# A change to a kernel

A Trainium2 kernel in raw Bass for eight cores. Each change is traced through the code before it is run; then its result is given, and at the end why.

## The reference

~~~python
import math
import jax, jax.numpy as jnp
from jax import lax
import numpy as np
D_MODEL = 1024
BATCH = 8
SEQ = 4096
DEPTH = 1
DEC_BATCH = 32
DEC_SEQ = 2048
PAST_LEN = 128
N_HEADS = 4
HEAD_DIM = 64
V_DIM = 2 * HEAD_DIM
ATT_WIDTH = N_HEADS * V_DIM
ROT_DIM = HEAD_DIM // 4
ROPE_THETA = 500000.0
Q_BLOCK = 128
CONV_CH = 512
CONV_K = 31
D_FF = 2816
N_BRANCH = 2
LN_EPS = 1e-5
ALPHA = (2.0 * DEPTH) ** 0.25
BETA = (8.0 * DEPTH) ** -0.25
Q_COLS = N_HEADS * 2 * HEAD_DIM
IN_COLS = 2 * Q_COLS + ATT_WIDTH + 2 * CONV_CH + N_BRANCH * D_MODEL
kernel_name = "hybrid_diffattn_conformer_gated_encoder"
def layer_norm(x, g, b):
    xf = x.astype(jnp.float32)
    mu = jnp.mean(xf, axis=-1, keepdims=True)
    var = jnp.mean(jnp.square(xf - mu), axis=-1, keepdims=True)
    y = (xf - mu) * lax.rsqrt(var + LN_EPS) * g.astype(jnp.float32) + b.astype(jnp.float32)
    return y.astype(x.dtype)
def rms_norm(x, g):
    xf = x.astype(jnp.float32)
    ms = jnp.mean(jnp.square(xf), axis=-1, keepdims=True)
    return (xf * lax.rsqrt(ms + LN_EPS) * g.astype(jnp.float32)).astype(x.dtype)
def swiglu(x, w_gate, w_up, w_down):
    return (jax.nn.silu(x @ w_gate) * (x @ w_up)) @ w_down
def rope_tables(seq, dtype):
    inv = ROPE_THETA ** (-jnp.arange(0, ROT_DIM, 2, dtype=jnp.float32) / ROT_DIM)
    ang = jnp.arange(seq, dtype=jnp.float32)[:, None] * inv[None, :]
    cos = jnp.cos(ang)[:, None, None, :].astype(dtype)
    sin = jnp.sin(ang)[:, None, None, :].astype(dtype)
    return cos, sin
def apply_rope(x, cos, sin):
    half = ROT_DIM // 2
    x1 = x[..., :half]
    x2 = x[..., half:ROT_DIM]
    xp = x[..., ROT_DIM:]
    return jnp.concatenate([x1 * cos - x2 * sin, x2 * cos + x1 * sin, xp], axis=-1)
def diff_attention(q, k, v, lam):
    B, S = q.shape[0], q.shape[1]
    nb = S // Q_BLOCK
    qb = (q * (HEAD_DIM ** -0.5)).reshape(B, nb, Q_BLOCK, N_HEADS, 2, HEAD_DIM)
    qb = qb.transpose(1, 0, 2, 3, 4, 5)
    def block(q_blk):
        s = jnp.einsum('bqhmd,bkhmd->bmhqk', q_blk, k)
        p = jax.nn.softmax(s.astype(jnp.float32), axis=-1)
        w = p[:, 0] - lam * p[:, 1]
        return jnp.einsum('bhqk,bkhe->bqhe', w.astype(v.dtype), v)
    o = lax.map(block, qb)
    return o.transpose(1, 0, 2, 3, 4).reshape(B, S, N_HEADS, V_DIM)
def conv_module(u, dw_w, dw_b, ln_g, ln_b, w_proj):
    y = lax.conv_general_dilated(
        u, dw_w.astype(u.dtype), window_strides=(1,),
        padding=[(CONV_K // 2, CONV_K // 2)],
        dimension_numbers=('NWC', 'WIO', 'NWC'),
        feature_group_count=CONV_CH) + dw_b
    y = jax.nn.silu(layer_norm(y, ln_g, ln_b))
    return y @ w_proj
def encoder_layer(x, l, p):
    lambda_init = 0.8 - 0.6 * math.exp(-0.3 * l)
    B, S, _ = x.shape
    h = swiglu(x, p['ffn1_w_gate'][l], p['ffn1_w_up'][l], p['ffn1_w_down'][l])
    x = layer_norm(ALPHA * x + 0.5 * h, p['ln1_g'][l], p['ln1_b'][l])
    z = x @ p['w_in'][l]
    c1 = Q_COLS
    c2 = 2 * Q_COLS
    c3 = c2 + ATT_WIDTH
    c4 = c3 + 2 * CONV_CH
    q, k, v, z_conv, z_gate = jnp.split(z, [c1, c2, c3, c4], axis=-1)
    cos, sin = rope_tables(S, x.dtype)
    q = apply_rope(q.reshape(B, S, N_HEADS, 2, HEAD_DIM), cos, sin)
    k = apply_rope(k.reshape(B, S, N_HEADS, 2, HEAD_DIM), cos, sin)
    v = v.reshape(B, S, N_HEADS, V_DIM)
    f32 = jnp.float32
    lam = (jnp.exp(jnp.sum(p['lambda_q1'][l].astype(f32) * p['lambda_k1'][l].astype(f32)))
           - jnp.exp(jnp.sum(p['lambda_q2'][l].astype(f32) * p['lambda_k2'][l].astype(f32)))
           + lambda_init)
    o = diff_attention(q, k, v, lam)
    o = rms_norm(o, p['subln_g'][l]) * (1.0 - lambda_init)
    a = o.reshape(B, S, ATT_WIDTH) @ p['w_att_proj'][l]
    za, zb = jnp.split(z_conv, 2, axis=-1)
    u = za * jax.nn.sigmoid(zb)
    c = conv_module(u, p['conv_dw_w'][l], p['conv_dw_b'][l],
                    p['conv_ln_g'][l], p['conv_ln_b'][l], p['w_conv_proj'][l])
    g = jax.nn.sigmoid(z_gate.reshape(B, S, N_BRANCH, D_MODEL) + p['b_gate'][l])
    m = g[:, :, 0] * a + g[:, :, 1] * c
    x = layer_norm(ALPHA * x + m @ p['w_out'][l], p['ln2_g'][l], p['ln2_b'][l])
    h = swiglu(x, p['ffn2_w_gate'][l], p['ffn2_w_up'][l], p['ffn2_w_down'][l])
    x = layer_norm(ALPHA * x + 0.5 * h, p['ln3_g'][l], p['ln3_b'][l])
    return x
def encoder_stack(x, p):
    for l in range(DEPTH):
        x = encoder_layer(x, l, p)
    return x
def setup_inputs(seed: int = 0) -> dict:
    key = jax.random.key(seed)
    ks = jax.random.split(key, 32)
    f32 = jnp.float32
    def nrm(k, shape, scale):
        return jax.random.normal(k, shape, f32) * scale
    L = DEPTH
    d = {}
    d['x_prompt'] = nrm(ks[0], (BATCH, SEQ, D_MODEL), 1.0)
    d['x_sample'] = nrm(ks[1], (DEC_BATCH, DEC_SEQ, D_MODEL), 1.0)
    d['ffn1_w_gate'] = nrm(ks[2], (L, D_MODEL, D_FF), D_MODEL ** -0.5)
    d['ffn1_w_up'] = nrm(ks[3], (L, D_MODEL, D_FF), D_MODEL ** -0.5)
    d['ffn1_w_down'] = nrm(ks[4], (L, D_FF, D_MODEL), BETA * D_FF ** -0.5)
    d['ln1_g'] = 1.0 + nrm(ks[5], (L, D_MODEL), 0.02)
    d['ln1_b'] = nrm(ks[6], (L, D_MODEL), 0.02)
    d['w_in'] = nrm(ks[7], (L, D_MODEL, IN_COLS), D_MODEL ** -0.5)
    d['b_gate'] = nrm(ks[8], (L, N_BRANCH, D_MODEL), 0.1)
    d['lambda_q1'] = nrm(ks[9], (L, HEAD_DIM), 0.1)
    d['lambda_k1'] = nrm(ks[10], (L, HEAD_DIM), 0.1)
    d['lambda_q2'] = nrm(ks[11], (L, HEAD_DIM), 0.1)
    d['lambda_k2'] = nrm(ks[12], (L, HEAD_DIM), 0.1)
    d['subln_g'] = 1.0 + nrm(ks[13], (L, V_DIM), 0.02)
    d['w_att_proj'] = nrm(ks[14], (L, ATT_WIDTH, D_MODEL), BETA * ATT_WIDTH ** -0.5)
    d['conv_dw_w'] = nrm(ks[15], (L, CONV_K, 1, CONV_CH), CONV_K ** -0.5)
    d['conv_dw_b'] = nrm(ks[16], (L, CONV_CH), 0.02)
    d['conv_ln_g'] = 1.0 + nrm(ks[17], (L, CONV_CH), 0.02)
    d['conv_ln_b'] = nrm(ks[18], (L, CONV_CH), 0.02)
    d['w_conv_proj'] = nrm(ks[19], (L, CONV_CH, D_MODEL), BETA * CONV_CH ** -0.5)
    d['w_out'] = nrm(ks[20], (L, D_MODEL, D_MODEL), BETA * D_MODEL ** -0.5)
    d['ln2_g'] = 1.0 + nrm(ks[21], (L, D_MODEL), 0.02)
    d['ln2_b'] = nrm(ks[22], (L, D_MODEL), 0.02)
    d['ffn2_w_gate'] = nrm(ks[23], (L, D_MODEL, D_FF), D_MODEL ** -0.5)
    d['ffn2_w_up'] = nrm(ks[24], (L, D_MODEL, D_FF), D_MODEL ** -0.5)
    d['ffn2_w_down'] = nrm(ks[25], (L, D_FF, D_MODEL), BETA * D_FF ** -0.5)
    d['ln3_g'] = 1.0 + nrm(ks[26], (L, D_MODEL), 0.02)
    d['ln3_b'] = nrm(ks[27], (L, D_MODEL), 0.02)
    return d
def reference(x_prompt, x_sample, ffn1_w_gate, ffn1_w_up, ffn1_w_down, ln1_g, ln1_b,
              w_in, b_gate, lambda_q1, lambda_k1, lambda_q2, lambda_k2, subln_g,
              w_att_proj, conv_dw_w, conv_dw_b, conv_ln_g, conv_ln_b, w_conv_proj,
              w_out, ln2_g, ln2_b, ffn2_w_gate, ffn2_w_up, ffn2_w_down, ln3_g, ln3_b):
    p = dict(ffn1_w_gate=ffn1_w_gate, ffn1_w_up=ffn1_w_up, ffn1_w_down=ffn1_w_down,
             ln1_g=ln1_g, ln1_b=ln1_b, w_in=w_in, b_gate=b_gate,
             lambda_q1=lambda_q1, lambda_k1=lambda_k1, lambda_q2=lambda_q2, lambda_k2=lambda_k2,
             subln_g=subln_g, w_att_proj=w_att_proj, conv_dw_w=conv_dw_w, conv_dw_b=conv_dw_b,
             conv_ln_g=conv_ln_g, conv_ln_b=conv_ln_b, w_conv_proj=w_conv_proj, w_out=w_out,
             ln2_g=ln2_g, ln2_b=ln2_b, ffn2_w_gate=ffn2_w_gate, ffn2_w_up=ffn2_w_up,
             ffn2_w_down=ffn2_w_down, ln3_g=ln3_g, ln3_b=ln3_b)
    y_prompt = encoder_stack(x_prompt, p)
    y_sample = encoder_stack(x_sample, p)
    return (y_prompt, y_sample)
~~~

## The kernel

This version passes the check below. Parts that the changes do not touch are left out, as marked.

~~~python
import math
from contextlib import ExitStack
import numpy as np
import concourse.bass as bass
import concourse.mybir as mybir
from concourse.bass_utils import run_bass_kernel_spmd
F32 = mybir.dt.float32
BF16 = mybir.dt.bfloat16
AF = mybir.ActivationFunctionType
ALU = mybir.AluOpType
D = 1024
FF = 2816
NFC = FF // 128
NDC = D // 128
ALPHA = 2.0 ** 0.25
EPS = 1e-5
LAMBDA_INIT = 0.8 - 0.6 * math.exp(-0.3 * 0)
CONV_K = 31
NCORES = 8
MAXT = 32
class Sem:
    __slots__ = ("h", "cnt")
    def __init__(self, h):
        self.h = h
        self.cnt = 0
class Tile:
    __slots__ = ("w", "r", "dsem", "name", "psum")
    def __init__(self, name="", psum=False):
        self.w = {}
        self.r = {}
        self.dsem = None
        self.name = name
        self.psum = psum
class Eng:
    def __init__(self, h, sem, name, is_pe=False):
        self.h = h
        self.sem = sem
        self.name = name
        self.is_pe = is_pe
        self.waited = {}
class K:
    def __init__(self, nc, es):
        self.nc = nc
        self.es = es
# ... lines 45 to 54 left out
    def _mksem(self, name):
        s = Sem(self.es.enter_context(self.nc.semaphore(name)))
        self.allsems.append(s)
        return s
    def dsem(self, kind):
        fl = self.freesems.setdefault(kind, [])
        if fl:
            s = fl.pop()
        else:
            self.nsem += 1
            s = self._mksem("s_%s%d" % (kind, self.nsem))
        self.phase_sems.append((kind, s))
        return s
    def _waits(self, eng, reads, writes):
        need = {}
        for t in reads:
# ... lines 71 to 84 left out
        for s, v in need.items():
            if eng.is_pe and s is eng.sem:
                continue
            if eng.waited.get(s, 0) < v:
                eng.h.wait_ge(s.h, v)
                eng.waited[s] = v
    def op(self, eng, fn, reads=(), writes=(), inc=True):
        self._waits(eng, reads, writes)
        ins = fn()
        s = eng.sem
        if inc:
            s.cnt += 1
            ins.then_inc(s.h, 1)
            seq = s.cnt
        else:
            seq = s.cnt + 1
        for t in reads:
            if t.r.get(s, 0) < seq:
                t.r[s] = seq
        for t in writes:
            if t.w.get(s, 0) < seq:
                t.w[s] = seq
        return ins
    def dma(self, q, out, in_, st, reads=(), writes=()):
        self._waits(q, reads, writes)
        kind = "sw" if q is self.pool else "hw"
        if st.dsem is None:
            st.dsem = self.dsem(kind)
            st.name = kind
        assert st.name == kind, "tile used by both DMA queue kinds"
        s = st.dsem
        q.h.dma_start(out=out, in_=in_).then_inc(s.h, 16)
        s.cnt += 16
        for t in reads:
            t.r[s] = s.cnt
        for t in writes:
            t.w[s] = s.cnt
    def barrier(self, keep=()):
        kept = {t.dsem for t in keep}
        for e in self.engs:
            for s in self.allsems:
                if s not in kept and s.cnt > 0 and e.waited.get(s, 0) < s.cnt:
                    e.h.wait_ge(s.h, s.cnt)
                    e.waited[s] = s.cnt
        for kind, s in self.phase_sems:
            if s not in kept:
                self.freesems.setdefault(kind, []).append(s)
        self.phase_sems = [(kind, s) for kind, s in self.phase_sems if s in kept]
def _sb(nc, es, name, shape, dt):
    return es.enter_context(nc.sbuf_tensor(name, shape, dt))
def ln_reduce(k, nc, xtj, xt_t, Yh, Yh_t, xscale, eps_eff, stat, stat_t, mhalf, mh_t):
    for h in range(2):
        k.op(k.dve, lambda h=h: nc.vector.scalar_tensor_tensor(
            out=xtj[:, h * 512:(h + 1) * 512], in0=xtj[:, h * 512:(h + 1) * 512], scalar=float(xscale),
            in1=Yh[h][:, :], op0=ALU.mult, op1=ALU.add), reads=[Yh_t[h], xt_t], writes=[xt_t])
    for h in range(2):
        k.op(k.dve, lambda h=h: nc.vector.bn_stats(out=stat[:, h * 6:(h + 1) * 6], in_=xtj[:, h * 512:(h + 1) * 512]),
             reads=[xt_t], writes=[stat_t])
    k.op(k.dve, lambda: nc.vector.bn_aggr(out=stat[:, 12:14], in_=stat[:, 0:12]), reads=[stat_t], writes=[stat_t])
    k.op(k.dve, lambda: nc.vector.tensor_scalar(out=stat[:, 14:15], in0=stat[:, 13:14], scalar1=float(eps_eff),
                                                scalar2=None, op0=ALU.add), reads=[stat_t], writes=[stat_t])
    k.op(k.pool, lambda: nc.gpsimd.tensor_tensor(out=stat[:, 15:16], in0=stat[:, 14:15], in1=mhalf[:, 0:1], op=ALU.pow),
         reads=[stat_t, mh_t], writes=[stat_t])
def ln_apply(k, nc, xtj, xt_t, gB, bB, gb_t, stat, stat_t, out_rows, out_t, last):
    k.op(k.dve, lambda: nc.vector.tensor_scalar(out=stat[:, 16:17], in0=stat[:, 12:13], scalar1=-1.0,
                                                scalar2=stat[:, 15:16], op0=ALU.mult, op1=ALU.mult),
         reads=[stat_t], writes=[stat_t])
    k.op(k.act, lambda: nc.scalar.activation(out=xtj[:, :], in_=xtj[:, :], func=AF.Identity,
                                             scale=stat[:, 15:16], bias=stat[:, 16:17]),
         reads=[xt_t, stat_t], writes=[xt_t])
    if last:
        k.op(k.dve, lambda: nc.vector.tensor_tensor(out=xtj[:, :], in0=xtj[:, :], in1=gB, op=ALU.mult),
             reads=[xt_t, gb_t], writes=[xt_t])
    else:
        k.op(k.pool, lambda: nc.gpsimd.tensor_tensor(out=xtj[:, :], in0=xtj[:, :], in1=gB, op=ALU.mult),
             reads=[xt_t, gb_t], writes=[xt_t])
    k.op(k.pool, lambda: nc.gpsimd.tensor_tensor(out=xtj[:, :], in0=xtj[:, :], in1=bB, op=ALU.add),
         reads=[xt_t, gb_t], writes=[xt_t])
    k.dma(k.sp, out_rows, xtj[:, :], xt_t, reads=[xt_t], writes=[out_t])
def ln_epilogue(k, nc, xtj, xt_t, Yh, Yh_t, xscale, eps_eff, gB, bB, cst_t, stat, stat_t, mhalf, out_rows, out_t, last):
    ln_reduce(k, nc, xtj, xt_t, Yh, Yh_t, xscale, eps_eff, stat, stat_t, mhalf, cst_t)
    ln_apply(k, nc, xtj, xt_t, gB, bB, cst_t, stat, stat_t, out_rows, out_t, last)
def piece(pieces, c):
    for lo, hi, t in pieces:
        if lo <= c < hi:
            return t
    raise ValueError("no piece holds this column")
class FfnWeights:
    def __init__(self, k, arena, Wg, Wu, Wd):
        self.k = k
        self.wg = arena[:, 0:22528].rearrange("p (c f) -> p c f", c=NDC)
        self.wu = arena[:, 22528:45056].rearrange("p (c f) -> p c f", c=NDC)
        self.wd = arena[:, 45056:67584].rearrange("p (c f) -> p c f", c=NFC)
        self.wg_p, self.wu_p, self.wd_p = [], [], []
        self.todo, self.tiles = [], []
        c0 = 0
        for w in (256, 512, 1024, 1024):
            for dst, src, pieces in ((self.wg, Wg, self.wg_p), (self.wu, Wu, self.wu_p)):
                t = Tile()
                pieces.append((c0, c0 + w, t))
                self.todo.append((dst[:, :, c0:c0 + w], src[:, c0:c0 + w].rearrange("(c p) f -> p c f", p=128), t))
                self.tiles.append(t)
            c0 += w
        c0 = 0
        for n in (2, 4, 8, 8):
            t = Tile()
            self.wd_p.append((c0, c0 + n, t))
            self.todo.append((self.wd[:, c0:c0 + n, :], Wd[c0 * 128:(c0 + n) * 128, :].rearrange("(c p) f -> p c f", p=128), t))
            self.tiles.append(t)
            c0 += n
    def load(self, n):
        for _ in range(min(n, len(self.todo))):
            dst, src, t = self.todo.pop(0)
            self.k.dma(self.k.pool, dst, src, t, writes=[t])
def ffn_phase(k, nc, T, xin, xin_t, fw, lnp, ln_idx, ident_d, xout, xout_t, pname, arena, tail=None):
    nb = T // 512
    wg, wu, wd = fw.wg, fw.wu, fw.wd
    with ExitStack() as es:
        cst = _sb(nc, es, pname + "cst", [128, 2 * D + 8], F32)
        identb = arena[:, 70912:71040]
        xt = [_sb(nc, es, pname + "xt%d" % i, [128, D], F32) for i in range(6)]
        xb = [arena[:, 67584 + i * D:67584 + (i + 1) * D] for i in range(3)]
        xb.append(_sb(nc, es, pname + "xb3", [128, D], BF16))
        xT = _sb(nc, es, pname + "xT", [128, NDC, 512], BF16)
        hT = _sb(nc, es, pname + "hT", [128, NFC, 512], BF16)
        sg = [_sb(nc, es, pname + "sg%d" % i, [128, 512], F32) for i in range(2)]
        stat = [arena[:, 70656 + i * 64:70656 + (i + 1) * 64].bitcast(F32) for i in range(4)]
        banks = [es.enter_context(nc.psum_tensor(pname + "bk%d" % i, [128, 512], F32)) for i in range(8)]
        cst_t, idb_t = Tile("cst"), Tile("idb")
        xt_t = [Tile("xt") for _ in range(6)]
        xb_t = [Tile("xb") for _ in range(4)]
        xT_t = [Tile("xT") for _ in range(NDC // 2)]
        hT_t = [Tile("hT") for _ in range(NFC)]
        sg_t = [Tile("sg") for _ in range(2)]
        stat_t = [Tile("stat") for _ in range(4)]
        bank_t = [Tile("bank", True) for _ in range(8)]
        gB = cst[:, 0:D]
        bB = cst[:, D:2 * D]
        mhalf = cst[:, 2 * D:2 * D + 1]
        def load_xb(b):
            for j in range(4):
                r0 = (b * 4 + j) * 128
                k.dma(k.pool, xb[j][:, :], xin[r0:r0 + 128, :], xb_t[j], reads=[xin_t[b]], writes=[xb_t[j]])
        def load_x(b, js):
            for j in js:
                ti = (b * 4 + j) % 6
                r0 = (b * 4 + j) * 128
                k.dma(k.sp, xt[ti][:, :], xin[r0:r0 + 128, :], xt_t[ti], reads=[xin_t[b]], writes=[xt_t[ti]])
        def transposes(dc):
            bk = (dc // 2) % 4
            PT = banks[bk][:, :].bitcast(BF16)
            for j in range(4):
                k.op(k.pe, lambda j=j, PT=PT: nc.tensor.transpose(
                    out=PT[:, (dc % 2) * 512 + j * 128:(dc % 2) * 512 + (j + 1) * 128],
                    in_=xb[j][:, dc * 128:(dc + 1) * 128], identity=identb[:, :]),
                    reads=[xb_t[j], idb_t], writes=[bank_t[bk]], inc=(j == 3))
            if dc % 2 == 1:
                src = PT[:, 0:1024].rearrange("p (c t) -> p c t", c=2)
                if bk % 2 == 0:
                    k.op(k.act, lambda src=src: nc.scalar.copy(out=xT[:, dc - 1:dc + 1, :], in_=src),
                         reads=[bank_t[bk]], writes=[xT_t[dc // 2]])
                else:
                    k.op(k.dve, lambda src=src: nc.vector.tensor_copy(out=xT[:, dc - 1:dc + 1, :], in_=src),
                         reads=[bank_t[bk]], writes=[xT_t[dc // 2]])
        load_xb(0)
        k.dma(k.pool, identb[:, :], ident_d[:, :], idb_t, writes=[idb_t])
        fw.load(99)
        wg_p, wu_p, wd_p = fw.wg_p, fw.wu_p, fw.wd_p
        k.dma(k.sp, gB, lnp[:, 2 * ln_idx, :], cst_t, writes=[cst_t])
        k.dma(k.sp, bB, lnp[:, 2 * ln_idx + 1, :], cst_t, writes=[cst_t])
        k.op(k.dve, lambda: nc.vector.memset(mhalf, -0.5), writes=[cst_t])
        for dc in range(NDC):
            transposes(dc)
        for b in range(nb):
            load_x(b, (0, 1, 2, 3) if b == 0 else (2, 3))
            for fc in range(NFC):
                A, B = (fc % 2) * 2, (fc % 2) * 2 + 1
# ... lines 262 to 298 left out
class Shared:
    def __init__(self, arena):
        self.wbig = arena[:, 0:20480].rearrange("p (c f) -> p c f", c=NDC)
        self.xw = arena[:, 20480:28672]
        self.watt = arena[:, 28672:32768].rearrange("p (c f) -> p c f", c=4)
        self.wcp = arena[:, 32768:36864].rearrange("p (c f) -> p c f", c=4)
        self.cw4 = arena[:, 36864:40960].rearrange("p (g i c) -> p g i c", g=16, i=8)
        self.cs = arena[:, 40960:41594].bitcast(F32)
        self.room = arena[:, 41594:71418]
        self.top = 0
        self.held = []
    def take(self, n, dt=BF16):
        w = n if dt == BF16 else 2 * n
        ap = self.room[:, self.top:self.top + w]
        self.top += w
        assert self.top <= 29824
        return ap if dt == BF16 else ap.bitcast(F32)
    def tile(self):
        t = Tile()
        self.held.append(t)
        return t
def claim(tiles, olds):
    for t in tiles:
        for o in olds:
            for m in (o.w, o.r):
                for s, v in m.items():
                    if t.r.get(s, 0) < v:
                        t.r[s] = v
GAP = -1
def mix_phase(k, nc, seqs, order, x1s, x1_t, w_in, rope_d, subg_d, lamv_d, ident_d,
# ... lines 329 to 332 left out
    NKT = Smax // 128
    with ExitStack() as es:
        win = sh.wbig
        identb = _sb(nc, es, "m_idb", [128, 128], BF16)
# ... lines 337 to 341 left out
        sh.top = 0
        xb = [sh.take(D) for _ in range(4)]
# ... lines 344 to 355 left out
        E = [_sb(nc, es, "m_E%d" % i, [128, 2, 512], BF16) for i in range(4)]
# ... lines 357 to 361 left out
        pbig = es.enter_context(nc.psum_tensor("m_pbig", [128, 8, 512], F32))
        banks = [pbig[:, i, :] for i in range(8)]
        bank_t = [Tile("bank", True) for _ in range(8)]
        def tiles(n):
            return [Tile() for _ in range(n)]
        idb_t, gsub_t, rope_t, lam_t, mh_t, zp_t = tiles(6)
        win_t = sh.win_t
        xb_t, xT_t, qf_t, qr_t, rt_t = tiles(4), [tiles(4) for _ in range(2)], tiles(4), tiles(4), tiles(2)
# ... lines 370 to 374 left out
        blocks = [(si, b) for si in order for b in range(nblk[si])]
        def load_xb(n):
            if n >= len(blocks):
                return
            si, b = blocks[n]
            gb = blk0[si] + b
            for j in range(4):
                r0 = (gb * 4 + j) * 128
                k.dma(k.pool, xb[j][:, :], x1s[r0:r0 + 128, :], xb_t[j], reads=[x1_t[gb]], writes=[xb_t[j]])
# ... lines 384 to 409 left out
        def fbank():
            if not st["solo"]:
                return 7
            st["rot"] += 1
            return st["rot"] % 8
        def transpose4(bk, srcs, col0):
            PT = banks[bk][:, :].bitcast(BF16)
            for i, (ap, t) in enumerate(srcs):
                k.op(k.pe, lambda i=i, ap=ap: nc.tensor.transpose(
                    out=PT[:, col0 + i * 128:col0 + (i + 1) * 128], in_=ap, identity=identb[:, :]),
                    reads=[t, idb_t], writes=[bank_t[bk]], inc=(i == len(srcs) - 1))
            return PT
        def rope(i, kt):
# ... lines 423 to 428 left out
            P = nc.gpsimd
# ... lines 430 to 439 left out
        def inproj():
            for n, (si, b) in enumerate(blocks):
                gb, u = blk0[si] + b, n % 2
                x_, x_t = xT[u], xT_t[u]
                for dp in range(4):
                    bk = fbank()
                    for dc in (2 * dp, 2 * dp + 1):
                        PT = transpose4(bk, [(xb[j][:, dc * 128:(dc + 1) * 128], xb_t[j]) for j in range(4)], (dc % 2) * 512)
# ... lines 448 to 454 left out
                def heads_up(j):
                    for w, (dst, dst_t) in enumerate(((qTb[u], qTb_t[u]), (kTb[u], kTb_t[u]))):
                        i = (j % 2) * 2 + w
                        bk = fbank()
                        PT = transpose4(bk, [(qr[i][:, h * 128:(h + 1) * 128], qr_t[i]) for h in range(4)], 0)
                        yield 225
                        k.op(k.dve, lambda PT=PT, dst=dst: nc.vector.tensor_copy(
                            out=dst[:, :, j * 128:(j + 1) * 128], in_=PT[:, 0:512].rearrange("p (h t) -> p h t", h=4)),
                            reads=[bank_t[bk]], writes=[dst_t])
                        yield GAP
# ... lines 465 to 519 left out
        BLOCK_NS = 160 * 216 + 16 * 225
        est = {"pe": 0.0, "dve": 0.0, "act": 0.0, "bank": 0.0, "sums": 0.0}
        exp_end = {}
        def dve_work(ns, after=0.0):
            est["dve"] = max(est["dve"], after, est["pe"]) + ns
            return est["dve"]
        fill = inproj()
        jobs, turned = [], set()
        def step():
            c = next(fill, None)
            if c is None:
                return None
            st["edge"] = c == GAP
            return c
# ... lines 534 to 570 left out
        def load_head(hi):
            if hi >= len(heads):
                return
            si, h = heads[hi]
            assert st["done"][si] == nblk[si]
            S, p = seqs[si], hi % 2
            own = range(blk0[si], blk0[si] + nblk[si])
            k.dma(k.sp, kH[p][:, 0:S], kTs[si][h], kH_t[p], reads=[kTs_t[g] for g in own], writes=[kH_t[p]])
            k.dma(k.sp, vH[p][:, 0:S // 128, :], Vs[si][h], vH_t[p], reads=[Vs_t[g] for g in own], writes=[vH_t[p]])
        def load_q(gi):
            if gi >= len(groups):
                return
            hi, b = groups[gi]
            si, h = heads[hi]
            gb, p = blk0[si] + b, gi % 3
            for m in range(2):
                k.dma(k.sp, qz[p][m][m * 64:(m + 1) * 64, :], qTs[gb][m * 64:(m + 1) * 64, h, :], qz_t[p],
                      reads=[qTs_t[gb]], writes=[qz_t[p]])
# ... lines 589 to 601 left out
        def values(ui):
            hi, si, h, b, kt = units[ui]
            nkt = seqs[si] // 128
            est["pe"] = max(est["pe"], exp_end[ui], est["sums"] if kt == 0 else 0.0) + 450
            for g in range(8):
                j, m, bk, o = g // 2, g % 2, 4 + g // 3, (g % 3) * 130
                k.op(k.pe, lambda j=j, m=m, bk=bk, o=o, g=g: nc.tensor.matmul(
                    banks[bk][:, o:o + 129], lhsT=E[ui % 4][:, m, j * 128:(j + 1) * 128], rhs=vH[hi % 2][:, kt, 0:129],
                    start=(kt == 0 and g % 3 == 0), stop=(kt == nkt - 1), skip_group_check=True),
                    reads=[E_t[ui % 4], vH_t[hi % 2]], writes=[bank_t[bk]], inc=(g in (2, 5, 7)))
        def finish(gi):
# ... lines 613 to 663 left out
            def turn():
                PT = transpose4(7, [(onb[p][:, j, :], onb_t[p]) for j in range(4)], 0)
                k.op(k.dve, lambda: nc.vector.tensor_copy(out=onT[p][:, :], in_=PT[:, 0:512]),
                     reads=[bank_t[7]], writes=[onT_t[p]])
                turned.add(gi)
                k.dma(k.sp, onTs[gb][:, h, :], onT[p][:, :], onT_t[p], reads=[onT_t[p]], writes=[on_t[gb]])
# ... lines 670 to 676 left out
        def rate(ui):
            done = sum(st["done"])
            r = 0.0
            for due, n in deadlines:
                if due > ui and n > done:
                    r = max(r, (n - done) * BLOCK_NS / (due - ui))
                elif n > done:
                    r = max(r, 4000.0)
            return r
# ... lines 686 to 711 left out
        for ui, (hi, si, h, b, kt) in enumerate(units):
# ... lines 713 to 729 left out
        for j in jobs:
            j()
        assert next(fill, None) is None and st.get("out")
        for job in after:
            job()
        sh.late()
        k.barrier()
        for t in sh.held:
            t.dsem = None
def merge_phase(k, nc, seqs, x1s, x1_t, w_in, w_att, w_cp, w_out, lnp, bgate_d, convw_d, convp_d, stack_d,
                x1Ts, x1T_t, uTs, us_t, onTs, on_t, x2s, x2_t, sh, fw):
    where = [(si, b) for si, S in enumerate(seqs) for b in range(S // 512)]
    nb = len(where)
    wgt, watt, wcp, cw4 = sh.wbig, sh.watt, sh.wcp, sh.cw4
    wout = sh.xw[:, :].rearrange("p (c f) -> p c f", c=NDC)
    sh.top = 0
    xT = [sh.take(4096).rearrange("p (c t) -> p c t", c=NDC) for _ in range(2)]
    u4 = sh.take(16 * 540).rearrange("p (g t) -> p g t", g=16)
    ysb = sh.take(2048, F32).rearrange("p (c t) -> p c t", c=4)
    ysq = sh.take(2048, F32).rearrange("p (c t) -> p c t", c=4)
    yp = sh.take(1024, F32).rearrange("p (c t) -> p c t", c=2)
    syT0 = sh.take(2048).rearrange("p (c t) -> p c t", c=4)
    cs = sh.cs
    bg, cp, cw, stk, ones, mhalf = (cs[:, 0:16], cs[:, 16:28], cs[:, 28:156], cs[:, 156:188], cs[:, 188:316], cs[:, 316:317])
    watt_t, wcp_t, wout_t, cw4_t, u4_t, cw_t, cp_t, bg_t, mh_t, on1_t = [sh.tile() for _ in range(10)]
    wg_t = [sh.tile() for _ in range(3)]
    xT_t = [sh.tile() for _ in range(2)]
    ysb_t, ysq_t = [sh.tile() for _ in range(4)], [sh.tile() for _ in range(4)]
    yp_t = [sh.tile() for _ in range(2)]
    syT_t = [sh.tile() for _ in range(2)]
    sh.claims = {"room": xT_t + [u4_t] + ysb_t + ysq_t + yp_t + [syT_t[0]], "win": wg_t, "xw": [wout_t]}
    cols = ((0, 256), (256, 512), (512, 1024))
    syT, banks, bank_t = [syT0, None], [], []
    def load_u4(b, rs=range(4)):
        if b >= nb:
            return
        si, lb = where[b]
        last = seqs[si] // 512 - 1
        deps = [us_t[b + x] for x in (-1, 0, 1) if 0 <= lb + x <= last]
        for r in rs:
            c0 = lb * 512 + r + 1
            k.dma(k.sp, u4[r * 32:(r + 1) * 32, :, :], uTs[si][:, c0:c0 + 540].rearrange("(g p) t -> p g t", p=32),
                  u4_t, reads=deps, writes=[u4_t])
    def load_xT(b):
        k.dma(k.sp, xT[b % 2][:, :, :], x1Ts[b], xT_t[b % 2], reads=[x1T_t[b]], writes=[xT_t[b % 2]])
    def begin():
        k.dma(k.sp, cw, convw_d[:, :], cw_t, writes=[cw_t])
        k.dma(k.sp, stk, stack_d[:, :], cw_t, writes=[cw_t])
        k.dma(k.sp, cp, convp_d[:, :], cp_t, writes=[cp_t])
        k.dma(k.sp, bg, bgate_d[:, :], bg_t, writes=[bg_t])
        k.op(k.dve, lambda: nc.vector.memset(mhalf, -0.5), writes=[mh_t])
        k.op(k.dve, lambda: nc.vector.memset(ones, 1.0), writes=[on1_t])
        k.op(k.dve, lambda: nc.vector.tensor_tensor(
            out=cw4[:, :, :, :].rearrange("p g i c -> p (g i) c"), in0=stk.unsqueeze(1).to_broadcast([128, 128, 32]),
            in1=cw.unsqueeze(2).to_broadcast([128, 128, 32]), op=ALU.mult), reads=[cw_t], writes=[cw4_t])
    def load_w(n):
        if n < 3:
            lo, hi = cols[n]
            for half in (0, 1024):
                k.dma(k.pool, wgt[:, :, half + lo:half + hi],
                      w_in[:, 2560 + half + lo:2560 + half + hi].rearrange("(c p) f -> p c f", p=128), wg_t[n], writes=[wg_t[n]])
        else:
            dst, src, t = ((watt, w_att, watt_t), (wcp, w_cp, wcp_t), (wout, w_out, wout_t))[n - 3]
            k.dma(k.pool, dst[:, :, :], src.rearrange("(c p) f -> p c f", p=128), t, writes=[t])
    def conv_chunk(c, at=None):
        bank, bk_t = at or (banks[4 + c], bank_t[4 + c])
        for i in range(8):
            for gg in range(4):
                k.op(k.pe, lambda i=i, gg=gg: nc.tensor.matmul(
                    bank[gg * 32:(gg + 1) * 32, :], lhsT=cw4[:, c * 4 + gg, i, :],
                    rhs=u4[:, c * 4 + gg, 4 * i:4 * i + 512], start=(i == 0), stop=(i == 7)),
                    reads=[cw4_t, u4_t], writes=[bk_t], inc=(i == 7 and gg == 3))
        if at:
            k.op(k.dve, lambda: nc.vector.tensor_scalar(out=ysb[:, c, :], in0=bank[:, :], scalar1=0.5, scalar2=cp[:, c:c + 1],
                                                        op0=ALU.mult, op1=ALU.add), reads=[bk_t, cp_t], writes=[ysb_t[c]])
        else:
            k.op(k.act, lambda: nc.scalar.activation(
                out=ysb[:, c, :], in_=bank[:, :], func=AF.Identity, scale=0.5, bias=cp[:, c:c + 1]),
                reads=[bk_t, cp_t], writes=[ysb_t[c]])
    def conv_sums():
        for c in (0, 1):
            k.op(k.dve, lambda c=c: nc.vector.tensor_tensor(out=ysq[:, c, :], in0=ysb[:, c, :], in1=ysb[:, c, :],
                                                            op=ALU.mult), reads=[ysb_t[c]], writes=[ysq_t[c]])
        for c in (2, 3):
            k.op(k.pool, lambda c=c: nc.gpsimd.tensor_tensor(out=ysq[:, c, :], in0=ysb[:, c, :], in1=ysb[:, c, :],
                                                             op=ALU.mult), reads=[ysb_t[c]], writes=[ysq_t[c]])
        for c in (0, 1):
            k.op(k.dve, lambda c=c: nc.vector.tensor_tensor(
                out=yp[:, c, :], in0=ysb[:, 2 * c, :], in1=ysb[:, 2 * c + 1, :], op=ALU.add),
                reads=[ysb_t[2 * c], ysb_t[2 * c + 1]], writes=[yp_t[c]])
        k.op(k.dve, lambda: nc.vector.tensor_tensor(out=yp[:, 0, :], in0=yp[:, 0, :], in1=yp[:, 1, :], op=ALU.add),
             reads=[yp_t[1]], writes=[yp_t[0]])
    def conv_squares():
        for lo, hi in ((0, 1), (2, 3), (0, 2)):
            k.op(k.dve, lambda lo=lo, hi=hi: nc.vector.tensor_tensor(
                out=ysq[:, lo, :], in0=ysq[:, lo, :], in1=ysq[:, hi, :], op=ALU.add),
                reads=[ysq_t[hi]], writes=[ysq_t[lo]])
    mean, tmpv = yp[:, 1, :], ysq[:, 1, :]
    mean_t, tmp_t = yp_t[1], ysq_t[1]
    def conv_mean(at=None):
        bank, bk_t = at or (banks[4], bank_t[4])
        k.op(k.pe, lambda: nc.tensor.matmul(bank[:, :], lhsT=ones, rhs=yp[:, 0, :], start=True, stop=True),
             reads=[on1_t, yp_t[0]], writes=[bk_t])
        k.op(k.dve, lambda: nc.vector.tensor_scalar(out=yp[:, 1, :], in0=bank[:, :], scalar1=1.0 / 512, scalar2=None, op0=ALU.mult),
             reads=[bk_t], writes=[yp_t[1]])
    def conv_var(at=None):
        bank, bk_t = at or (banks[5], bank_t[5])
        k.op(k.pe, lambda: nc.tensor.matmul(bank[:, :], lhsT=ones, rhs=ysq[:, 0, :], start=True, stop=True),
             reads=[on1_t, ysq_t[0]], writes=[bk_t])
        k.op(k.dve, lambda: nc.vector.tensor_tensor(out=tmpv, in0=mean, in1=mean, op=ALU.mult), reads=[mean_t], writes=[tmp_t])
        k.op(k.dve, lambda: nc.vector.scalar_tensor_tensor(out=tmpv, in0=bank[:, :], scalar=1.0 / 512, in1=tmpv,
                                                           op0=ALU.mult, op1=ALU.subtract),
             reads=[bk_t, tmp_t], writes=[tmp_t])
        k.op(k.dve, lambda: nc.vector.tensor_scalar(out=tmpv, in0=tmpv, scalar1=float(EPS), scalar2=None, op0=ALU.add),
             reads=[tmp_t], writes=[tmp_t])
    def conv_root():
        k.op(k.act, lambda: nc.scalar.activation(out=tmpv, in_=tmpv, func=AF.Sqrt), reads=[tmp_t], writes=[tmp_t])
        k.op(k.dve, lambda: nc.vector.reciprocal(out=tmpv, in_=tmpv), reads=[tmp_t], writes=[tmp_t])
    def conv_scale(cs):
        for c in cs:
            k.op(k.dve, lambda c=c: nc.vector.tensor_tensor(out=ysb[:, c, :], in0=ysb[:, c, :], in1=mean, op=ALU.subtract),
                 reads=[ysb_t[c], mean_t], writes=[ysb_t[c]])
            k.op(k.pool, lambda c=c: nc.gpsimd.tensor_tensor(out=ysb[:, c, :], in0=ysb[:, c, :], in1=tmpv, op=ALU.mult),
                 reads=[ysb_t[c], tmp_t], writes=[ysb_t[c]])
    def conv_act(b):
        so, so_t = syT[b % 2], syT_t[b % 2]
        for c in range(4):
            k.op(k.act, lambda c=c: nc.scalar.activation(out=so[:, c, :], in_=ysb[:, c, :], func=AF.Silu,
                                                         scale=cp[:, 4 + c:5 + c], bias=cp[:, 8 + c:9 + c]),
                 reads=[ysb_t[c], cp_t], writes=[so_t])
    def early():
        for _ in range(2):
            yield lambda: None
# ... lines 863 to 871 left out
        for c in range(4):
            yield lambda c=c: conv_chunk(c, sh.bank)
            for _ in range(4):
                yield lambda: None
        yield conv_sums
        for _ in range(8):
            yield lambda: None
        yield conv_squares
        yield lambda: conv_mean(sh.bank)
        for _ in range(6):
            yield lambda: None
        yield lambda: conv_var(sh.bank)
    def late():
        conv_root()
        conv_scale(range(4))
        conv_act(0)
    sh.begin, sh.early, sh.late = begin, early, late
    yield
    with ExitStack() as es:
        gbb = _sb(nc, es, "g_gbb", [128, 2 * D], F32)
        gB, bB = gbb[:, 0:D], gbb[:, D:2 * D]
        xt = [_sb(nc, es, "g_xt%d" % i, [128, D], F32) for i in range(6)]
        onT = [_sb(nc, es, "g_onT%d" % i, [128, 4, 512], BF16) for i in range(2)]
        syT[1] = _sb(nc, es, "g_syT1", [128, 4, 512], BF16)
        sga = [_sb(nc, es, "g_sga%d" % i, [128, 512], F32) for i in range(2)]
        sgc = [_sb(nc, es, "g_sgc%d" % i, [128, 512], F32) for i in range(2)]
        mT = _sb(nc, es, "g_mT", [128, NDC, 512], BF16)
        stat = [_sb(nc, es, "g_st%d" % i, [128, 32], F32) for i in range(4)]
        banks.extend(es.enter_context(nc.psum_tensor("g_bk%d" % i, [128, 512], F32)) for i in range(8))
# ... lines 901 to 907 left out
        def load_blk(b):
            if b >= nb:
                return
            load_xT(b)
            load_on(b)
        def load_on(b):
            k.dma(k.sp, onT[b % 2][:, :, :], onTs[b], onT_t[b % 2], reads=[on_t[b]], writes=[onT_t[b % 2]])
        def load_x(b, js):
            for j in js:
                ti = (b * 4 + j) % 6
                r0 = (b * 4 + j) * 128
                k.dma(k.sp, xt[ti][:, :], x1s[r0:r0 + 128, :], xt_t[ti], reads=[x1_t[b]], writes=[xt_t[ti]])
# ... lines 920 to 925 left out
        GA, GC, AT, CT = 0, 1, 2, 3
        pend = []
        def finish_ln(keep):
            while len(pend) > keep:
                pend.pop(0)()
        for b in range(nb):
# ... lines 932 to 937 left out
            for dm in range(NDC):
# ... lines 939 to 963 left out
                if dm == 2 and b > 0:
                    load_x(b, (2, 3))
                if not more:
                    continue
                if dm == 1 and b == 0:
                    conv_chunk(0)
                    conv_chunk(1)
                if dm == (1 if b == 0 else 0):
                    conv_chunk(2)
                    conv_chunk(3)
                    load_u4(b + 2)
                if dm == 1:
                    conv_sums()
                elif dm == 3:
                    conv_squares()
                elif dm == 4:
                    conv_mean()
                    conv_var()
                elif dm == 5:
                    conv_root()
                elif dm == 6:
                    conv_scale(range(4))
                elif dm == 7:
                    conv_act(b + 1)
            if b + 2 < nb:
                conv_chunk(0)
                conv_chunk(1)
            for j in range(4):
                Yb = [6, 7] if j % 2 == 0 else [4, 5]
                for h in range(2):
                    for dm in range(NDC):
                        k.op(k.pe, lambda dm=dm, h=h, j=j, Yb=Yb: nc.tensor.matmul(
                            banks[Yb[h]][:, :], lhsT=mT[:, dm, j * 128:(j + 1) * 128], rhs=wout[:, dm, h * 512:(h + 1) * 512],
                            start=(dm == 0), stop=(dm == NDC - 1)),
                            reads=[mT_t[dm], wout_t], writes=[bank_t[Yb[h]]], inc=(dm == NDC - 1))
                ti = (b * 4 + j) % 6
                r0 = (b * 4 + j) * 128
                ln_reduce(k, nc, xt[ti], xt_t[ti], [banks[Yb[0]], banks[Yb[1]]], [bank_t[Yb[0]], bank_t[Yb[1]]],
                          ALPHA, EPS, stat[j], stat_t[j], mhalf, mh_t)
                finish_ln(1)
                pend.append(lambda ti=ti, j=j, r0=r0, b=b: ln_apply(
                    k, nc, xt[ti], xt_t[ti], gB, bB, gb_t, stat[j], stat_t[j], x2s[r0:r0 + 128, :], x2_t[b], b == nb - 1))
                if j == 1 and more:
                    load_x(b + 1, (0, 1))
        claim(fw.tiles, sh.held)
        fw.load(2)
        finish_ln(0)
        fw.load(99)
        k.barrier(fw.tiles)
def build(seqs):
    T = sum(seqs)
    nb = T // 512
    nc = bass.Bass("TRN2", target_bir_lowering=False)
    def din(name, shape, dt=F32):
        return nc.dram_tensor(name, shape, dt, kind="ExternalInput").ap()
    def scratch(name, shape):
        return nc.dram_tensor(name, shape, BF16, kind="Internal").ap()
    x = din("x", [T, D])
    wg1, wu1, wd1 = din("wg1", [D, FF]), din("wu1", [D, FF]), din("wd1", [FF, D])
    wg2, wu2, wd2 = din("wg2", [D, FF]), din("wu2", [D, FF]), din("wd2", [FF, D])
    w_in = din("w_in", [D, 4608])
    w_att, w_cp, w_out = din("w_att", [512, D]), din("w_cp", [512, D]), din("w_out", [D, D])
    lnp = din("lnp", [128, 6, D])
    rope_d = din("rope", [128, MAXT, 32])
    convw_d = din("convw", [128, 128])
    stack_d = din("stack", [128, 32])
    convp_d = din("convp", [128, 12])
    bgate_d = din("bgate", [128, 16])
    subg_d = din("subg", [128, 128])
    lamv_d = din("lamv", [128, 256])
    ident_d = din("ident", [128, 128])
    y = nc.dram_tensor("y", [T, D], F32, kind="ExternalOutput").ap()
    x1Ts = scratch("x1Ts", [nb, 128, NDC, 512])
    qTs = scratch("qTs", [nb, 128, 4, 512])
    onTs = scratch("onTs", [nb, 128, 4, 512])
    kTs = [scratch("kTs%d" % i, [4, 128, S]) for i, S in enumerate(seqs)]
    Vs = [scratch("Vs%d" % i, [4, 128, S // 128, 130]) for i, S in enumerate(seqs)]
    uTs = [scratch("uTs%d" % i, [512, S + 32]) for i, S in enumerate(seqs)]
    with ExitStack() as es:
        k = K(nc, es)
        x_t, y_t, x1T_t, us_t, on_t = [[Tile() for _ in range(nb)] for _ in range(5)]
        arena = _sb(nc, es, "arena", [128, 71424], BF16)
        fw1, fw2 = FfnWeights(k, arena, wg1, wu1, wd1), FfnWeights(k, arena, wg2, wu2, wd2)
        sh = Shared(arena)
        sh.win_t = [sh.tile() for _ in range(5)]
        def load_win():
            claim(sh.win_t, fw1.tiles)
            for i in (0, 1, 2, 4, 3):
                k.dma(k.pool, sh.wbig[:, :, i * 512:(i + 1) * 512],
                      w_in[:, i * 512:(i + 1) * 512].rearrange("(c p) f -> p c f", p=128), sh.win_t[i], writes=[sh.win_t[i]])
        ffn_phase(k, nc, T, x, x_t, fw1, lnp, 0, ident_d, y, y_t, "a_", arena, load_win)
        for t in sh.win_t:
            t.dsem = None
        merge = merge_phase(k, nc, seqs, y, y_t, w_in, w_att, w_cp, w_out, lnp, bgate_d, convw_d, convp_d, stack_d,
                            x1Ts, x1T_t, uTs, us_t, onTs, on_t, y, y_t, sh, fw2)
        next(merge)
        mix_phase(k, nc, seqs, range(len(seqs)), y, y_t, w_in, rope_d, subg_d, lamv_d, ident_d,
                  x1Ts, x1T_t, qTs, kTs, Vs, uTs, us_t, onTs, on_t, sh, sh.early())
        for _ in merge:
            pass
        ffn_phase(k, nc, T, y, y_t, fw2, lnp, 2, ident_d, y, y_t, "b_", arena)
        k.barrier()
    return nc
def rope_table():
    inv = (np.float32(500000.0) ** (-(np.arange(0, 16, 2, dtype=np.float32)) / np.float32(16))).astype(np.float32)
    pos = np.arange(MAXT * 128, dtype=np.float32)
    ang = (pos[:, None] * inv[None, :]).astype(np.float32)
    cos = np.cos(ang).astype(np.float32)
    sin = np.sin(ang).astype(np.float32)
    tab = np.concatenate([cos, cos, -sin, sin], axis=1)
    return np.ascontiguousarray(tab.reshape(MAXT, 128, 32).transpose(1, 0, 2))
def prep_shared(inp):
    f = lambda a: np.ascontiguousarray(np.asarray(a, dtype=np.float32))
    sh = {}
# ... lines 1078 to 1088 left out
    sh["stack"] = np.ascontiguousarray(np.tile(np.eye(32, dtype=np.float32), (4, 1)))
# ... lines 1090 to 1098 left out
SEQS = [4096, 2048, 2048, 2048, 2048]
def kernel(**inp):
    sh = prep_shared(inp)
# ... lines 1102 to 1111 left out
    yp = np.empty_like(xp)
# ... lines 1113 to 1115 left out
        yp[c] = yc[0:4096]
# ... lines 1117 to 1120 left out
~~~

## The check

Each version is built for the chip and then run in the instruction-level simulator with its race detector on. The run must end, and the outputs must be finite and agree with the reference within bounds. A version can fail by a data race, a semaphore race, a deadlock, NaN or inf, wrong values, a read of memory that it has not written, or a refusal by the build. The simulator fills memory that was never written with NaN and refuses most reads of bytes that still belong to an earlier tile. The race detector takes semaphore waits and drains, with what follows from them, as order. Queue order serves between TensorE's matmuls and transposes, except in the row-tile case below; on another engine it does not order a compute instruction's write after an earlier compute instruction's read, whatever the distance. It also counts as data races, when nothing orders them, two engines on one PSUM bank and 32-partition quadrant, reads included; two matmuls from different row tiles of one tiling mode into one bank and quadrant; and two Pool instructions in which different Q7 cores both read or both write the same 16 partitions, the cores being counted from each operand's start partition. A wait on an engine's compute instruction covers its earlier compute instructions. Most reads of SBUF or PSUM bytes last written under another tensor's name are refused, padding included.

## Change 1, to the kernel above

~~~diff
--- before.py
+++ after.py
@@ -185,6 +185,11 @@
                 self.todo.append((dst[:, :, c0:c0 + w], src[:, c0:c0 + w].rearrange("(c p) f -> p c f", p=128), t))
                 self.tiles.append(t)
             c0 += w
+        self.xb = [arena[:, 67584 + i * D:67584 + (i + 1) * D] for i in range(3)]
+        self.identb = arena[:, 70912:71040]
+        self.xb_t = [Tile("xb") for _ in range(4)]
+        self.idb_t = Tile("idb")
+        self.rows = 0
         c0 = 0
         for n in (2, 4, 8, 8):
             t = Tile()
@@ -196,23 +201,29 @@
         for _ in range(min(n, len(self.todo))):
             dst, src, t = self.todo.pop(0)
             self.k.dma(self.k.pool, dst, src, t, writes=[t])
+    def load_first(self, n, xin, xin_t, ident_d):
+        if self.rows == 0:
+            self.k.dma(self.k.pool, self.identb[:, :], ident_d[:, :], self.idb_t, writes=[self.idb_t])
+        for j in range(self.rows, n):
+            self.k.dma(self.k.pool, self.xb[j][:, :], xin[j * 128:(j + 1) * 128, :], self.xb_t[j],
+                       reads=[xin_t[0]], writes=[self.xb_t[j]])
+        self.rows = n
 def ffn_phase(k, nc, T, xin, xin_t, fw, lnp, ln_idx, ident_d, xout, xout_t, pname, arena, tail=None):
     nb = T // 512
     wg, wu, wd = fw.wg, fw.wu, fw.wd
     with ExitStack() as es:
         cst = _sb(nc, es, pname + "cst", [128, 2 * D + 8], F32)
-        identb = arena[:, 70912:71040]
+        identb, idb_t, xb_t = fw.identb, fw.idb_t, fw.xb_t
         xt = [_sb(nc, es, pname + "xt%d" % i, [128, D], F32) for i in range(6)]
-        xb = [arena[:, 67584 + i * D:67584 + (i + 1) * D] for i in range(3)]
-        xb.append(_sb(nc, es, pname + "xb3", [128, D], BF16))
+        fw.xb.append(_sb(nc, es, pname + "xb3", [128, D], BF16))
+        xb = fw.xb
         xT = _sb(nc, es, pname + "xT", [128, NDC, 512], BF16)
         hT = _sb(nc, es, pname + "hT", [128, NFC, 512], BF16)
         sg = [_sb(nc, es, pname + "sg%d" % i, [128, 512], F32) for i in range(2)]
         stat = [arena[:, 70656 + i * 64:70656 + (i + 1) * 64].bitcast(F32) for i in range(4)]
         banks = [es.enter_context(nc.psum_tensor(pname + "bk%d" % i, [128, 512], F32)) for i in range(8)]
-        cst_t, idb_t = Tile("cst"), Tile("idb")
+        cst_t = Tile("cst")
         xt_t = [Tile("xt") for _ in range(6)]
-        xb_t = [Tile("xb") for _ in range(4)]
         xT_t = [Tile("xT") for _ in range(NDC // 2)]
         hT_t = [Tile("hT") for _ in range(NFC)]
         sg_t = [Tile("sg") for _ in range(2)]
@@ -246,8 +257,7 @@
                 else:
                     k.op(k.dve, lambda src=src: nc.vector.tensor_copy(out=xT[:, dc - 1:dc + 1, :], in_=src),
                          reads=[bank_t[bk]], writes=[xT_t[dc // 2]])
-        load_xb(0)
-        k.dma(k.pool, identb[:, :], ident_d[:, :], idb_t, writes=[idb_t])
+        fw.load_first(4, xin, xin_t, ident_d)
         fw.load(99)
         wg_p, wu_p, wd_p = fw.wg_p, fw.wu_p, fw.wd_p
         k.dma(k.sp, gB, lnp[:, 2 * ln_idx, :], cst_t, writes=[cst_t])
@@ -736,7 +746,7 @@
         k.barrier()
         for t in sh.held:
             t.dsem = None
-def merge_phase(k, nc, seqs, x1s, x1_t, w_in, w_att, w_cp, w_out, lnp, bgate_d, convw_d, convp_d, stack_d,
+def merge_phase(k, nc, seqs, x1s, x1_t, w_in, w_att, w_cp, w_out, lnp, bgate_d, convw_d, convp_d, stack_d, ident_d,
                 x1Ts, x1T_t, uTs, us_t, onTs, on_t, x2s, x2_t, sh, fw):
     where = [(si, b) for si, S in enumerate(seqs) for b in range(S // 512)]
     nb = len(where)
@@ -806,24 +816,30 @@
             k.op(k.act, lambda: nc.scalar.activation(
                 out=ysb[:, c, :], in_=bank[:, :], func=AF.Identity, scale=0.5, bias=cp[:, c:c + 1]),
                 reads=[bk_t, cp_t], writes=[ysb_t[c]])
-    def conv_sums():
-        for c in (0, 1):
-            k.op(k.dve, lambda c=c: nc.vector.tensor_tensor(out=ysq[:, c, :], in0=ysb[:, c, :], in1=ysb[:, c, :],
-                                                            op=ALU.mult), reads=[ysb_t[c]], writes=[ysq_t[c]])
-        for c in (2, 3):
-            k.op(k.pool, lambda c=c: nc.gpsimd.tensor_tensor(out=ysq[:, c, :], in0=ysb[:, c, :], in1=ysb[:, c, :],
-                                                             op=ALU.mult), reads=[ysb_t[c]], writes=[ysq_t[c]])
-        for c in (0, 1):
-            k.op(k.dve, lambda c=c: nc.vector.tensor_tensor(
-                out=yp[:, c, :], in0=ysb[:, 2 * c, :], in1=ysb[:, 2 * c + 1, :], op=ALU.add),
-                reads=[ysb_t[2 * c], ysb_t[2 * c + 1]], writes=[yp_t[c]])
+    def square(eng, c):
+        e = nc.vector if eng is k.dve else nc.gpsimd
+        k.op(eng, lambda: e.tensor_tensor(out=ysq[:, c, :], in0=ysb[:, c, :], in1=ysb[:, c, :], op=ALU.mult),
+             reads=[ysb_t[c]], writes=[ysq_t[c]])
+    def pair(c):
+        k.op(k.dve, lambda: nc.vector.tensor_tensor(
+            out=yp[:, c, :], in0=ysb[:, 2 * c, :], in1=ysb[:, 2 * c + 1, :], op=ALU.add),
+            reads=[ysb_t[2 * c], ysb_t[2 * c + 1]], writes=[yp_t[c]])
+    def both():
         k.op(k.dve, lambda: nc.vector.tensor_tensor(out=yp[:, 0, :], in0=yp[:, 0, :], in1=yp[:, 1, :], op=ALU.add),
              reads=[yp_t[1]], writes=[yp_t[0]])
+    def add_square(lo, hi):
+        k.op(k.dve, lambda: nc.vector.tensor_tensor(
+            out=ysq[:, lo, :], in0=ysq[:, lo, :], in1=ysq[:, hi, :], op=ALU.add),
+            reads=[ysq_t[hi]], writes=[ysq_t[lo]])
+    def conv_sums():
+        for c in range(4):
+            square(k.dve if c < 2 else k.pool, c)
+        pair(0)
+        pair(1)
+        both()
     def conv_squares():
         for lo, hi in ((0, 1), (2, 3), (0, 2)):
-            k.op(k.dve, lambda lo=lo, hi=hi: nc.vector.tensor_tensor(
-                out=ysq[:, lo, :], in0=ysq[:, lo, :], in1=ysq[:, hi, :], op=ALU.add),
-                reads=[ysq_t[hi]], writes=[ysq_t[lo]])
+            add_square(lo, hi)
     mean, tmpv = yp[:, 1, :], ysq[:, 1, :]
     mean_t, tmp_t = yp_t[1], ysq_t[1]
     def conv_mean(at=None):
@@ -845,10 +861,12 @@
     def conv_root():
         k.op(k.act, lambda: nc.scalar.activation(out=tmpv, in_=tmpv, func=AF.Sqrt), reads=[tmp_t], writes=[tmp_t])
         k.op(k.dve, lambda: nc.vector.reciprocal(out=tmpv, in_=tmpv), reads=[tmp_t], writes=[tmp_t])
-    def conv_scale(cs):
+    def conv_center(cs):
         for c in cs:
             k.op(k.dve, lambda c=c: nc.vector.tensor_tensor(out=ysb[:, c, :], in0=ysb[:, c, :], in1=mean, op=ALU.subtract),
                  reads=[ysb_t[c], mean_t], writes=[ysb_t[c]])
+    def conv_scale(cs):
+        for c in cs:
             k.op(k.pool, lambda c=c: nc.gpsimd.tensor_tensor(out=ysb[:, c, :], in0=ysb[:, c, :], in1=tmpv, op=ALU.mult),
                  reads=[ysb_t[c], tmp_t], writes=[ysb_t[c]])
     def conv_act(b):
@@ -883,7 +901,9 @@
         yield lambda: conv_var(sh.bank)
     def late():
         conv_root()
-        conv_scale(range(4))
+        for c in range(4):
+            conv_center((c,))
+            conv_scale((c,))
         conv_act(0)
     sh.begin, sh.early, sh.late = begin, early, late
     yield
@@ -973,18 +993,30 @@
                     conv_chunk(3)
                     load_u4(b + 2)
                 if dm == 1:
-                    conv_sums()
+                    square(k.pool, 2)
+                    square(k.pool, 3)
+                    pair(0)
+                    square(k.dve, 0)
+                elif dm == 2:
+                    pair(1)
+                    both()
+                    square(k.dve, 1)
                 elif dm == 3:
-                    conv_squares()
+                    conv_mean()
+                    add_square(0, 1)
                 elif dm == 4:
-                    conv_mean()
+                    add_square(2, 3)
+                    add_square(0, 2)
+                    conv_center((0,))
+                elif dm == 5:
                     conv_var()
-                elif dm == 5:
+                    conv_center((1,))
+                elif dm == 6:
                     conv_root()
-                elif dm == 6:
+                    conv_center((2,))
+                elif dm == 7:
+                    conv_center((3,))
                     conv_scale(range(4))
-                elif dm == 7:
-                    conv_act(b + 1)
             if b + 2 < nb:
                 conv_chunk(0)
                 conv_chunk(1)
@@ -1000,16 +1032,19 @@
                 r0 = (b * 4 + j) * 128
                 ln_reduce(k, nc, xt[ti], xt_t[ti], [banks[Yb[0]], banks[Yb[1]]], [bank_t[Yb[0]], bank_t[Yb[1]]],
                           ALPHA, EPS, stat[j], stat_t[j], mhalf, mh_t)
+                if j == 0 and more:
+                    conv_act(b + 1)
                 finish_ln(1)
                 pend.append(lambda ti=ti, j=j, r0=r0, b=b: ln_apply(
                     k, nc, xt[ti], xt_t[ti], gB, bB, gb_t, stat[j], stat_t[j], x2s[r0:r0 + 128, :], x2_t[b], b == nb - 1))
                 if j == 1 and more:
                     load_x(b + 1, (0, 1))
-        claim(fw.tiles, sh.held)
+        early = fw.tiles + fw.xb_t[0:3] + [fw.idb_t]
+        claim(early, sh.held)
+        fw.load_first(3, x2s, x2_t, ident_d)
         fw.load(2)
         finish_ln(0)
-        fw.load(99)
-        k.barrier(fw.tiles)
+        k.barrier(early)
 def build(seqs):
     T = sum(seqs)
     nb = T // 512
@@ -1054,7 +1089,7 @@
         ffn_phase(k, nc, T, x, x_t, fw1, lnp, 0, ident_d, y, y_t, "a_", arena, load_win)
         for t in sh.win_t:
             t.dsem = None
-        merge = merge_phase(k, nc, seqs, y, y_t, w_in, w_att, w_cp, w_out, lnp, bgate_d, convw_d, convp_d, stack_d,
+        merge = merge_phase(k, nc, seqs, y, y_t, w_in, w_att, w_cp, w_out, lnp, bgate_d, convw_d, convp_d, stack_d, ident_d,
                             x1Ts, x1T_t, uTs, us_t, onTs, on_t, y, y_t, sh, fw2)
         next(merge)
         mix_phase(k, nc, seqs, range(len(seqs)), y, y_t, w_in, rope_d, subg_d, lamv_d, ident_d,
~~~

### Trace

1. The diff in order.
 - `FfnWeights.__init__`: owns `xb` (three arena slices from 67584), `identb` (70912:71040), `xb_t`, `idb_t`, `rows`.
 - `load_first(n, ...)`: loads `identb` once, then rows `self.rows` to n-1 on the Pool queue.
 - `ffn_phase`: takes these from `fw`, appends `xb3`, and calls `load_first(4)` in place of `load_xb(0)` plus the identity load.
 - `merge_phase`: a new parameter `ident_d`, also added at the call.
 - `conv_sums` and `conv_squares` are split into `square`, `pair`, `both`, `add_square`; `conv_scale` into `conv_center` and `conv_scale`.
 - `late()`: centre and scale per chunk.
 - `dm` loop: statistics respread over dm 1 to 7 (banks 4 and 5, `yp`, `ysq`, `ysb`); `conv_act(b + 1)` leaves dm 7.
 - `j` loop: `conv_act(b + 1)` is issued at j == 0 after `ln_reduce`.
 - Tail: `claim` over `early`, `load_first(3, x2s, ...)`, no `fw.load(99)`, `barrier(early)`.

2. First use of `load_first`, phase a_. `rows` is 0, so `identb` is loaded and rows 0 to 3 follow; `fw.xb.append` comes before the call, so `xb[3]` exists. `xb_t` has four tiles. In phase b_, `rows` is 3, so the identity is skipped and only row 3 is loaded, into `b_xb3`. All bytes that `transposes` reads therefore have a writer under the tensor's own name, and `reads=[xb_t[j], idb_t]` waits for it.

3. Do the early rows in the merge tail land on live bytes? The room begins at 41594. The takes sum as: xT 8192, u4 to 16832, ysb to 20928, ysq to 25024, yp to 27072, syT0 to 29120. Rows 0 to 2 cover arena 67584 to 70656, which is room 25990 to 29062: part of `yp` and most of `syT0`. `identb` at room 29318 lies past the merge phase's takes. Both `yp_t` and `syT_t` come from `sh.tile()`, so they are in `sh.held`. `claim(early, sh.held)` copies their read and write marks into `t.r`, and `writes=[self.xb_t[j]]` hands these to `_waits`. Its body is partly left out, but that is its plain purpose, and `fw.load(2)` relied on the same path.

4. The source of those rows is `x2s[j*128:...]` with `reads=[x2_t[0]]`. Block 0's four `ln_apply` calls are popped long before the tail, each by `k.dma(k.sp, out_rows, ..., writes=[out_t])`, so the Pool queue waits on their full DMA counts. The new early read is covered.

5. What leaves with `fw.load(99)`? The rest of the weights now load from `ffn_phase`'s own `fw.load(99)`, after `k.barrier(early)`. The barrier skips only the semaphores of `early`; the tiles not loaded yet have `dsem` None, which merely puts None into `kept`. Kept semaphores remain in `phase_sems` and are not returned to the free list, so no one else can take them. The weights' claimed marks are behind the barrier. This hunk holds.

6. Statistics order, b = 0. dm 1: `square(k.pool, 2)`, `square(k.pool, 3)`, `pair(0)` writes yp[0], `square(k.dve, 0)`. dm 2: `pair(1)` writes yp[1], `both()` folds it into yp[0], `square(k.dve, 1)`. dm 3: `conv_mean()` reads yp[0] through bank 4 and then overwrites yp[1], whose sum was already consumed; `add_square(0, 1)` reads ysq[1]. dm 4: the other two sums, then `conv_center((0,))`. dm 5: `conv_var()` overwrites ysq[1] as `tmpv`, after its reader at dm 3.

7. Does centring spoil a square? Chunk 0 is squared at dm 1 and centred at dm 4; chunk 1 at dm 2 and dm 5; chunks 2 and 3 are squared on Pool at dm 1 and centred at dm 6 and 7. The Pool reads are recorded on `ysb_t[2]` and `ysb_t[3]`, which `conv_center` names in `writes`. The values match the old arithmetic: `mean` is ready at dm 3, `tmpv` is rooted and inverted at dm 6, and `conv_scale(range(4))` runs at dm 7. `late()` keeps the former per-chunk order.

8. Now the moved activation. The lines that stand between dm 7 and the j loop are unchanged: `if b + 2 < nb:`, `conv_chunk(0)`, `conv_chunk(1)`. What does `conv_chunk` write without `at`? Its last branch is `nc.scalar.activation(out=ysb[:, c, :], in_=bank[:, :], func=AF.Identity, scale=0.5, bias=cp[:, c:c + 1])`. So it refills ysb[0] and ysb[1].

9. Run b = 0, with nb = 12288 / 512 = 24. At dm 7 ysb[0..3] holds block 1, centred, and then scaled. Next 0 + 2 < 24 holds, and u4 was refilled by `load_u4(b + 2)` at dm 1, so `conv_chunk(0)` and `conv_chunk(1)` put block 2's raw convolution into ysb[0] and ysb[1]. Only afterwards, at j == 0, does `conv_act(1)` read `ysb[:, c, :]` for c = 0 to 3 and write `syT[1]`. Before the diff it ran at dm 7, ahead of these refills.

10. Is some copy of block 1's chunks 0 and 1 kept elsewhere? `ysb` has four chunks and one buffer; `conv_act` indexes `ysb[:, c, :]` with no block index. Nothing printed saves them. The tile marks do not help: they make the refill wait for the Pool multiply, and then `conv_act` is issued on ScalarE with a read of `ysb_t[0]` after that write. The accesses are properly ordered, in the wrong program order, so there is no race to report.

11. Extent. A middle trip, b = 10: `conv_act(11)` takes chunks 0 and 1 of raw block 12, chunks 2 and 3 of normalised block 11. Last overwriting trip, b = 21: 23 < 24. At b = 22 no refill occurs and block 23 is right; block 0 comes from `late()` and is right. So blocks 1 to 22 have 256 of 512 convolution channels taken from the next block's rows without mean removal or variance scaling.

12. Size and kind. The raw convolution is finite and written, so Silu yields finite values and no unwritten bytes are read. Those channels enter `w_conv_proj`, are gated and added through `w_out` before the second layer norm, so most output rows shift by far more than bf16 rounding. The later statistics for block b+2 still see the raw chunks 0 and 1, so nothing compounds.

13. Weighing. Early loads, semaphore keeping and the respread statistics close at the lines cited. The one fault met on every schedule is the swap of `conv_chunk(0)` and `conv_chunk(1)` with `conv_act(b + 1)`. The forecast is a run that ends cleanly with finite, wrong values.

Verdict before the run: it gives wrong values (chance of passing: 3 in 100).

### Result

The version gave wrong values.

~~~text
output 0 (8, 4096, 1024): relative error 6.825e-02 (under 2e-2 is asked for); farthest at (2, 2531, 265): 2.1947267055511475 for 1.7650083303451538
output 1 (32, 2048, 1024): relative error 7.061e-02 (under 2e-2 is asked for); farthest at (17, 1725, 945): 1.5137279033660889 for 1.0762137174606323
~~~

## Trying a fix

Steps 8 to 11 found this fault. Relative errors 6.825e-02 (output 0) and 7.061e-02 (output 1), against 2e-2, fit refilled `ysb` chunks 0 and 1 read by `conv_act(b + 1)`. The refill must follow that call at j == 0; moving it keeps the activation's new place.

~~~diff
--- before.py
+++ after.py
@@ -1018,7 +1018,4 @@
                     conv_center((3,))
                     conv_scale(range(4))
-            if b + 2 < nb:
-                conv_chunk(0)
-                conv_chunk(1)
             for j in range(4):
                 Yb = [6, 7] if j % 2 == 0 else [4, 5]
@@ -1035,4 +1032,7 @@
                 if j == 0 and more:
                     conv_act(b + 1)
+                    if b + 2 < nb:
+                        conv_chunk(0)
+                        conv_chunk(1)
                 finish_ln(1)
                 pend.append(lambda ti=ti, j=j, r0=r0, b=b: ln_apply(
~~~

All four chunks of block b+1 are read before chunks 0 and 1 are refilled, and the read marks on `ysb_t` hold the refill back. The refill uses banks 4 and 5, while j == 0 uses 6 and 7; the products of j == 1 wait for its evacuation through `bank_t`. `u4` still holds block b+2. No buffer grows. The remaining risk is an early-load fault that the wrong values did not show, which looks small. Chance of passing: 93 in 100.

The patched version passed the check.

The run confirms that reading all four chunks before the refill removes the wrong values; the patched version was not run on a chip. This cures the fault and keeps the activation at j == 0. It gives up issuing two chunks' convolution products ahead of the j loop. That marks hold the refill and the j == 1 products back rests on the partly left-out `_waits`. The early loads were not tested alone.

## Why change 1 failed

The deciding rule comes from the code: a single buffer's reader must precede its next writer in program order, because the marks order accesses only in the order in which they are issued. Before the change, `conv_act(b + 1)` under dm 7 stood ahead of the refill, whose write then had to wait for that read. The same waits would order a chip's accesses the same way, so the failing version would read the wrong chunks there too.

The trace in hindsight. The forecast was right, and by the real cause. Steps 8 and 9 decided it. The counts hold: 12288 / 512 = 24, refills for b = 0 to 21, hence blocks 1 to 22, and 256 of 512 channels. The room sums in step 3 hold too: 29120 at the end of syT0, 25990 to 29062 for the three rows, 29318 for `identb`.

Step 3 rested on the partly left-out `_waits`. The failing result does not itself prove the early loads, but the patched version keeps `load_first`, the claim, `k.barrier(early)` and the respread statistics unchanged and passes. That settles the doubts about them for the check as a whole, though no run tested them alone.

To carry over. When a consumer is moved later in a software-pipelined loop, look in the lines it crosses for the next block's writer of the same single buffer; automatic waits follow program order and will faithfully order the wrong sequence.
